# A change to a kernel

A Trainium2 kernel in raw Bass. Each change is traced through the code before it is run; then its result is given, and at the end why.

## The inputs

From the reference program:

~~~python
D_MODEL = 1024
BATCH = 1
SEQ = 512
DEPTH = 1
HEAD_DIM = 64
D_MIX = D_MODEL
A_HEADS = D_MIX // 2 // HEAD_DIM
A_KV = A_HEADS // 4
B_HEADS = D_MIX // 2 // HEAD_DIM
B_KV = B_HEADS // 4
D_A = A_HEADS * HEAD_DIM
D_B = B_HEADS * HEAD_DIM
KV_A = A_KV * HEAD_DIM
KV_B = B_KV * HEAD_DIM
N_HEADS_TOTAL = A_HEADS + B_HEADS
SWA_WINDOW = 128
ATTN_BLOCK = 128
CMP_LEN = 32
CMP_STRIDE = 16
CMP_HIDDEN = 256
SEL_LEN = 64
SEL_TOPK = 16
NSA_WINDOW = 512
NSA_Q_CHUNK = 32
N_NSA_BRANCHES = 3
N_BUCKETS = 32
MAX_DISTANCE = 128
FORCE_BONUS = 1e4
EPS = 1e-6
PROJ_SIZES = (D_A, KV_A, KV_A, D_A,
              D_B, KV_B, KV_B, KV_B, KV_B, KV_B, KV_B, D_B, B_HEADS * N_NSA_BRANCHES)
D_PROJ = sum(PROJ_SIZES)
CONV_WIDTH = D_MODEL
CONV_K = 3
RET_HEADS = 4
RET_QK_DIM = D_MODEL // RET_HEADS
RET_V_DIM = 2 * RET_QK_DIM
RET_QK = RET_HEADS * RET_QK_DIM
RET_V = RET_HEADS * RET_V_DIM
CHUNK = 128
ROPE_BASE = 10000.0
D_FF = -(-8 * D_MODEL // (3 * 256)) * 256
def setup_inputs(seed=0):
    out = dict(first_inputs(seed))
    for name, value in second_inputs(seed + 1).items():
        if name != "x":
            out[name + "_2"] = value
    return out
def setup_inputs(seed=0):
    import zlib
    import numpy as np
    out = dict(_drawn_inputs(seed))
    spreads = {}
    factors = {'b_ada': 8.0,
     'norm_gain': 3.95,
     'b_nsa_gate': 8.0,
     'q_gain_a': 8.0,
     'k_gain_a': 8.0,
     'sinks': 32.564,
     'q_gain_b': 8.0,
     'k_gain_cmp': 8.0,
     'k_gain_sel': 8.0,
     'k_gain_win': 8.0,
     'cmp_pos_k': 8.0,
     'w_cmp_k1': 3.727,
     'w_cmp_k2': 3.877,
     'rel_bias': 2.795,
     'g_ret_2': 14.527,
     'g_ffn_2': 5.334}
    for name, (base, spread) in spreads.items():
        noise = np.random.default_rng([zlib.crc32(name.encode()), seed]).standard_normal(out[name].shape)
        drawn = base * np.exp(spread * noise) if base else spread * noise
        out[name] = __import__('jax').numpy.asarray(drawn.astype(out[name].dtype))
    for name, factor in factors.items():
        out[name] = (out[name] * factor).astype(out[name].dtype)
    return out
~~~

## The kernel

This version passes the check below. Parts that the changes do not touch are left out, as marked.

~~~python
from contextlib import ExitStack
import numpy as np
import concourse.bass as bass
from concourse import mybir
F32 = mybir.dt.float32
F32R = mybir.dt.float32r
ACT = mybir.ActivationFunctionType
ALU = mybir.AluOpType
AX = mybir.AxisListType.X
P = 128
S = 512
NI = S // P
D = 1024
KT = D // P
SLOTS = 4
AHEAD = 2
HD = 64
# ... lines 18 to 24 left out
D_FF = 2816
FT = D_FF // P
# ... lines 27 to 32 left out
V_C, V_ADA, V_NORM, V_CONV, V_RET, V_MIX, V_FFN, V_FIN, V_GAIN = 0, 8, 32, 40, 64, 80, 88, 96, 104
N_VEC = 110
# ... lines 35 to 37 left out
_, U_Z, U_GB, U_WO, U_CONV, U_YA, U_QKV, U_GATE, U_YR, U_O, U_FF, U_DOWN = (
    sum(PHASE_UNITS[:n]) for n in range(len(PHASE_UNITS)))
_, O_Z, O_GB, O_WO, O_CONV, O_YA, O_QKV, O_GATE, O_YR, O_O, O_FF, O_DOWN = (
    sum(PHASE_OUTS[:n]) for n in range(len(PHASE_OUTS)))
N_OUTS = sum(PHASE_OUTS)
U_PAIRED = 18
# ... lines 44 to 47 left out
NORM_O = [O_WO, O_O, O_DOWN]
# ... lines 49 to 72 left out
        self.eng, self.sem, self.base, self.n, self.it, self.per = eng, sem, 0, 0, None, 0
# ... lines 74 to 77 left out
    def wait(self):
        v = self.base + self.n
        self.eng.wait_ge(self.sem, v if self.it is None else self.it * self.per + v)
    def begin(self, it, per, first=0):
        self.base += self.n
        self.n, self.it, self.per = 0, it, per
        self.base -= first * per
        self.first = first
    def end(self, count):
        assert self.n == self.per, (self.n, self.per)
        self.base += self.first * self.per + count * self.per
        self.n, self.it = 0, None
def at(it, per, base):
    return base if it is None else it * per + base
def hybrid_block(nc, x, c, w_ada, b_ada, norm_gain, w_in, b_nsa_gate, q_gain_a, k_gain_a, sinks,
# ... lines 93 to 98 left out
    with ExitStack() as stack:
        KB = 1024
        BASE = 16512
        def sb(name, shape, kb, dt=F32):
            return nc.alloc_sbuf_tensor_at(name, shape, dt, offset=BASE + int(kb * KB))
        def sem(name):
            return stack.enter_context(nc.semaphore(name))
# ... lines 106 to 114 left out
        col = const("columns", [P, N_VEC])
# ... lines 116 to 121 left out
        mod = const("mod", [P, 24])
# ... lines 123 to 145 left out
        decay = const("decay_logits", [P, 8])
        lg = const("log_decay", [P, 8])
        lt = const("log_decay_steps", [P, 5, 8])
# ... lines 149 to 156 left out
        R = 60
        x_t = sb("x_t", [P, KT, S], R + 131)
# ... lines 159 to 175 left out
        h_hi = sb("h_hi", [P, KT, S], R + 48, F32R)
        h_lo = sb("h_lo", [P, KT, S], R + 64, F32R)
        proj = sb("proj", [P, 24, S], R + 80)
# ... lines 179 to 187 left out
        o_tmp = sb("out_tmp", [P, S], R + 42)
# ... lines 189 to 206 stand in the diff
        strip2 = sb("strip2", [P, STRIP], R + 87)
# ... lines 208 to 226 left out
        val3 = sb("ret_val3", [P, S], 58)
# ... lines 228 to 238 stand in the diff
        act_lo = sb("act_lo", [P, FT, S], R + 44, F32R)
        y_out = sb("y_out", [P, KT, S], R + 99)
# ... lines 241 to 252 stand in the diff
                 "vt_mm vt_ev cs_mm csub_done cexp_done ctr_mm cpt_d cpt_a co_mm co_done "
                 "s_mm s_bias s_exp t_mm pt_d pt_a pv_mm comb_done arg_done sinkexp_done ytr_mm yf_done yh_done yl_done "
                 "spill_done lgexp_done delta_done af_done ah_done al_done "
                 "lgt_done strip_done rot_done qkh_done qkl_done vtr_mm vh_done vl_done rs_mm pm_done ph_done pl_done rpv_mm "
                 "hsum_done mu_mm sub_done hsq_done hssq_done rst_mm rms2_done rrs_done rbc_mm val_done rh_done rl_done "
# ... lines 258 to 288 stand in the diff
        def dve_convert(dve, it, per, u, kts=KT):
            slot = u % SLOTS
            dve.wait_ge(hi_done, at(it, per, u + 1))
            nc.vector.tensor_tensor(wlo[:, slot, 0:kts], raw[:, slot, 0:kts], whi[:, slot, 0:kts].bitcast(F32),
                                    ALU.subtract).then_inc(lo_done, 1)
        def act_out(act, it, per, u, dst, o, func, scale=1.0):
            count = at(it, per, u + 1)
            apart(act, it)
            act.wait_ge(unit_done, count)
            act.activation(dst, ps[:, o % 4], func, scale=scale).then_inc(evac, 1)
        def apart(eng, it):
            if it is not None:
                eng.wait_ge(hi_done, 1)
        def tile_of(t, it, per, n):
# ... lines 303 to 308 stand in the diff
        w_out_v = w_out[0].rearrange("(k p) n -> p k n", p=P)
        w_in2_v = w_in_2[0].rearrange("(k p) n -> p k n", p=P)
        w_ya_v = w_a_out_2[0].rearrange("(k p) n -> p k n", p=P)
        w_yr_v = w_r_out_2[0].rearrange("(k p) n -> p k n", p=P)
        w_o_v = w_o_2[0].rearrange("(k p) n -> p k n", p=P)
        w_g_v = w_ff_gate_2[0].rearrange("(k p) n -> p k n", p=P)
        w_u_v = w_ff_up_2[0].rearrange("(k p) n -> p k n", p=P)
# ... lines 316 to 319 left out
        def _(sp):
# ... lines 321 to 326 left out
            def load(it, per, u, src, kts=KT):
                slot = u % SLOTS
                if u >= SLOTS:
                    converted = at(it, per, u - 3)
                    apart(sp, it)
                    sp.wait_ge(hi_done, converted)
                    sp.wait_ge(lo_done, converted)
                sp.dma_start(raw[:, slot, 0:kts], src).then_inc(raw_in[slot], 16)
            def load_pair(u, dst, dst2, src, src2):
                if u >= SLOTS:
# ... lines 337 to 343 stand in the diff
            for u in range(4):
                load_halves(u, IN_COLS[u])
            sp.wait_ge(m["line_out"], 16)
            sp.wait_ge(m["far_done"], 1)
# ... lines 348 to 356 left out
            for u in range(16, 24):
# ... lines 358 to 360 left out
                else:
                    load(None, 0, u, w_in_v[:, :, a:a + P])
# ... lines 363 to 375 stand in the diff
                    load(it, 4, U_YA + 2 * t + 1, w_ya_v[:, :, wide((it * 2 + t) * P)])
            with sp.Fori(0, 4) as it:
# ... lines 378 to 383 left out
            with sp.Fori(0, 2) as it:
                for k in range(12):
# ... lines 386 to 390 left out
                    load(it, 12, U_GATE + k, w_in2_v[:, :, wide(cut)])
            with sp.Fori(0, 2) as it:
# ... lines 393 to 405 stand in the diff
                    kts = KT if part < 2 else FT - 2 * KT
                    load(it, 12, U_DOWN + k, w_d_v[:, 8 * part:8 * part + kts, wide(it * 512 + t * P)], kts)
            for n, i in enumerate(FIN_ORDER):
                sp.wait_ge(m["fin_a"], n + 1)
# ... lines 410 to 413 left out
        def _(pool):
# ... lines 415 to 485 left out
            def norm_rs(q):
                pool.wait_ge(nrm["ms_done"], q + 1)
                rsqrt(rstd[:], msq[:], NI).then_inc(nrm["rs_done"], 1)
# ... lines 489 to 495 stand in the diff
                   allow_small_or_imprecise_dtypes=True).then_inc(m["delta_done"], 1)
# ... lines 497 to 524 left out
        def _(act):
# ... lines 526 to 544 left out
            for k in range(KT):
                act.wait_ge(m["th_done"], k + 1)
                a.activation(h_hi[:, k], t_h[:, k], ACT.Identity, bias=mod[:, k:k + 1]).then_inc(m["hh_done"], 1)
            for n in range(8):
                act_convert(act, None, 0, n + AHEAD)
# ... lines 550 to 560 stand in the diff
                    act.wait_ge(evac, NORM_TILES[t] + 1)
                a.activation(proj[:, 20 + t % 4], proj[:, NORM_TILES[t]], ACT.Square).then_inc(m["sq_done"], 1)
            for n in range(16, 24):
# ... lines 564 to 574 left out
                if n == 22:
                    act.wait_ge(m["c1_mm"], 2)
                    for t in range(2):
                        hidden = ps[:, 7, 192 + 64 * t:256 + 64 * t].rearrange("p (g n) -> p g n", g=2)
                        a.activation(hid_v[:, t], hidden.unsqueeze(2).to_broadcast([P, 2, 4, NC_PAD]),
# ... lines 580 to 586 stand in the diff
                        act.wait_ge(m["xp_done"], 2)
# ... lines 588 to 606 left out
            for s in range(STEPS):
# ... lines 608 to 624 left out
                if n == 0 and G >= 1 and G <= N_GROUPS and (G - 1) % 3 == 0:
                    act.wait_ge(m["arg_done"], (G - 1) // 3 + 1)
                    a.activation(sink_exp[:], sink_arg[:], ACT.Exp).then_inc(m["sinkexp_done"], 1)
                for half in range(2):
                    i = tail_at(s - half - 1)
                    if i is not None:
# ... lines 631 to 662 stand in the diff
                    act_out(act, it, 4, U_YA + 2 * t, tt[:, t], O_YA + 2 * t, ACT.Sigmoid)
# ... lines 664 to 720 left out
            with act.Fori(0, 2) as it:
                for k in range(8):
                    act_convert(act, it, 8, U_YR + k + AHEAD)
                    if k % 2:
                        act_out(act, it, 8, U_YR + k, yr_t[:, (k // 2) % 2], O_YR + k // 2, ACT.Copy)
                        count = at(it, 4, k // 2 + 1)
# ... lines 727 to 753 stand in the diff
                a.activation(out_tok[:, i, 0:512], ps[:, 4 + i], ACT.Copy, scale=rstd[:, i:i + 1]).then_inc(m["fin_a"], 1)
        @block.vector
        def _(dve):
# ... lines 757 to 759 left out
            v.tensor_copy(col[:, 0:V_CONV], ps[:, 7, 0:V_CONV]).then_inc(m["col_done"], 1)
# ... lines 761 to 801 left out
            for n in range(8):
# ... lines 803 to 810 left out
                for k in (2 * n - 2, 2 * n - 1) if 1 <= n <= 4 else ():
# ... lines 812 to 814 left out
                    else:
# ... lines 816 to 818 left out
                        if k < KT - 1:
# ... lines 820 to 828 stand in the diff
                    own.wait()
# ... lines 830 to 935 left out
            for s in range(STEPS):
# ... lines 937 to 988 left out
                for half in range(2):
                    i = tail_at(s - half)
                    if i is not None:
# ... lines 992 to 995 left out
                        v.tensor_tensor(y_f[:, half], ps[:, 6 + half].rearrange("p (t d) -> p t d", t=4),
                                        proj[:, z:z + 4, i * P:(i + 1) * P], ALU.mult).then_inc(m["yf_done"], 1)
                    i = tail_at(s - half - 2)
                    if i is not None:
                        dve.wait_ge(m["yh_done"], 2 * i + half + 1)
# ... lines 1001 to 1093 stand in the diff
                    dve_convert(dve, it, 4, U_YA + 2 * t + AHEAD)
                    dve_convert(dve, it, 4, U_YA + 2 * t + 1 + AHEAD)
                    dve.wait_ge(evac, at(it, 4, O_YA + 2 * t + 2))
# ... lines 1097 to 1195 left out
            with dve.Fori(0, 2) as it:
                own.begin(it, 4)
                for k in range(8):
                    dve_convert(dve, it, 8, U_YR + k + AHEAD)
                    if k % 2:
# ... lines 1201 to 1206 left out
                        v.tensor_tensor(tile_of(m_lo, it, 4, t), mg_t[:], tile_of(m_hi, it, 4, t).bitcast(F32),
                                        ALU.subtract).then_inc(m["ml_done"], 1)
                        dve.wait_ge(m["ml_done"], at(it, 4, t + 1))
# ... lines 1210 to 1230 stand in the diff
                t, part = divmod(k, 3)
# ... lines 1232 to 1238 stand in the diff
                dve.wait_ge(m["fin_mm"], NI + n)
                v.tensor_scalar(out_tok[:, i, 512:1024], ps[:, i], rstd[:, i:i + 1], None, ALU.mult).then_inc(m["fin_d"], 1)
        @block.tensor
        def _(pe):
# ... lines 1243 to 1282 left out
            for n in range(8):
                pe_unit(pe, None, 0, n, 0, n, h_hi, h_lo, hi_sem=m["hh_done"] if n == 0 else None,
                        lo_sem=m["hl_done"] if n == 0 else None)
                if n == 3:
                    pe.wait_ge(m["vec2_in"], VEC2_DMAS * 16)
                    trans(ps[:, 7, 0:N_VEC], vec[0:N_VEC, :], N_VEC)
                    trans(ps[:, 7, P:P + 2 * CMP_T], vec2[:], 2 * CMP_T).then_inc(m["col_t"], 1)
# ... lines 1290 to 1298 stand in the diff
                    mm = pe.matmul(ps[:, 4, 8 * t + 2 * i:8 * t + 2 * i + 2], proj[:, 20 + t % 4, blk(i)], half_sel[:],
# ... lines 1300 to 1432 left out
            def norm_sums(q, scratch):
                pe.wait_ge(nrm["ss_done"], q * (KT + 1) + KT + 1)
# ... lines 1435 to 1453 stand in the diff
                    pe_unit(pe, it, 4, U_YA + 2 * t + 1, 4, O_YA + 2 * t + 1, a_hi, a_lo,
                            hi_sem=m["ah_done"] if t == 0 else None, lo_sem=m["al_done"] if t == 0 else None)
# ... lines 1456 to 1501 left out
            with pe.Fori(0, 2) as it:
                for k in range(8):
# ... lines 1504 to 1525 stand in the diff
                mm.then_inc(m["fin_mm"], 1)
            pe.wait_ge(nrm["t_done"], 2 * KT + 4)
# ... lines 1528 to 1578 left out
~~~

## The check

Each version is built for the chip and then run in the instruction-level simulator with its race detector on. The run must end, and the outputs must be finite and agree with the reference within bounds. A version can fail by a data race, a semaphore race, a deadlock, NaN or inf, wrong values, a read of memory that it has not written, or a refusal by the build. The simulator fills memory that was never written with NaN and refuses most reads of bytes that still belong to an earlier tile.

## Change 1, to the kernel above

~~~diff
--- before.py
+++ after.py
@@ -189,18 +189,21 @@
         y_f = sb("y_f", [P, 2, NI, P], R + 44)
         y_hi = sb("y_hi", [P, KT, S], R + 48, F32R)
         y_lo = sb("y_lo", [P, KT, S], R + 64, F32R)
-        g_hi = sb("g_hi", [P, KT, S], R, F32R)
-        g_lo = sb("g_lo", [P, KT, S], R + 16, F32R)
+        xg_hi = sb("x_gain_hi", [P, KT, S], R, F32R)
+        xg_lo = sb("x_gain_lo", [P, KT, S], R + 16, F32R)
+        g_hi = sb("g_hi", [P, KT, S], R + 48, F32R)
+        g_lo = sb("g_lo", [P, KT, S], R + 64, F32R)
         ya = sb("ya", [P, KT, S], R + 32)
-        conv_ev = sb("conv_evac", [P, 2, 3, S], R + 48)
-        t_g = sb("t_g", [P, KT, S], R + 60)
-        u_pad = sb("u_pad", [P, S + 2], R + 76.5)
-        conv_t = sb("conv_t", [P, S], R + 79)
-        tt = sb("temps", [P, 5, S], R + 88)
+        conv_ev = sb("conv_evac", [P, 2, 3, S], R + 32)
+        t_n = sb("t_norm", [P, 2, S], R + 44)
+        u_pad = sb("u_pad", [P, S + 2], R + 80)
+        conv_t = sb("conv_t", [P, S], R + 82.25)
+        rb = sb("rstd_rows", [P, 2, S], R + 84.5)
+        tt = sb("temps", [P, 5, S], R + 89)
         a_hi = sb("a_hi", [P, KT, S], R + 99, F32R)
         a_lo = sb("a_lo", [P, KT, S], R + 115, F32R)
-        ret = sb("ret", [P, 16, S], R + 48)
-        ret_hi = sb("ret_hi", [P, 16, S], R + 48, F32R)
+        ret = sb("ret", [P, 16, S], R)
+        ret_hi = sb("ret_hi", [P, 16, S], R, F32R)
         ret_lo = sb("ret_lo", [P, 16, S], R + 99, F32R)
         strip = sb("strip", [P, STRIP], R + 80)
         delta = sb("delta", [P, STRIP], R + 83.5)
@@ -228,11 +231,13 @@
         sig_r = sb("sigmoid_r", [P, KT, S], R + 131)
         yr_t = sb("yr_part", [P, 2, S], 56)
         mg_t = sb("merged_t", [P, S], R + 96)
-        m_hi = sb("m_hi", [P, KT, S], R, F32R)
-        m_lo = sb("m_lo", [P, KT, S], R + 16, F32R)
+        m_hi = sb("m_hi", [P, KT, S], R + 48, F32R)
+        m_lo = sb("m_lo", [P, KT, S], R + 64, F32R)
         x1_back = sb("x1_back", [P, KT, S], R + 80)
         tt_o = sb("temps_o", [P, 5, S], R + 32)
-        t_f = sb("t_f", [P, KT, S], R + 48)
+        xf_hi = sb("x_ffn_hi", [P, KT, S], R, F32R)
+        xf_lo = sb("x_ffn_lo", [P, KT, S], R + 16, F32R)
+        t_f = sb("t_f", [P, 2, S], R + 80)
         f_hi = sb("f_hi", [P, KT, S], R + 99, F32R)
         f_lo = sb("f_lo", [P, KT, S], R + 115, F32R)
         act_hi = sb("act_hi", [P, FT, S], R, F32R)
@@ -241,12 +246,11 @@
         out_tok = sb("out_tok", [P, NI, D], R)
         ps = nc.alloc_psum_tensor("ps", [P, 8, S], F32)
         raw_in = [sem(f"raw_in{s}") for s in range(SLOTS)]
-        raw_in2 = [sem(f"raw_in2_{s}") for s in range(SLOTS)]
         hi_done, lo_done = sem("hi_done"), sem("lo_done")
         unit_done = sem("unit_done")
         evac = sem("evac")
         names = ("dve_own pool_own vec_in vec2_in misc_in x_in adag_in onehot_in line_out band_in w1_in sh_in "
-                 "tab_in consts csilu_done col_t col_done x_tr x_ev sumsq_done line_mm line_ev "
+                 "tab_in consts csilu_done gate_done silu_done col_t col_done x_tr x_ev sumsq_done line_mm line_ev "
                  "rms_in rms_rs rms_bc ada_done mod_mm mod_done th_done hh_done hl_done adag_done modg_mm "
                  "band_fill sq_done st_mm hms_done hrs_done bc_mm qk_done gb_mm gb_add gb_done "
                  "xp_done c1_mm hid_done c2_mm kc_ev kcsq_done kst_mm rw_done kms_done krs_done kbc_mm kcmp_done vbd_done "
@@ -258,31 +262,34 @@
                  "back_in pool_own2 ob_done decay_done hpair_done ret_ev far_done mg_done mh_done ml_done prod_done fh_done fl_done fin_mm fin_a fin_d out_done").split()
         m = {n: sem(n) for n in names}
         ada_in = [sem(f"ada_in{k}") for k in range(KT // 2)]
-        nrm = {n: sem(n) for n in ("x_done xsq_done ss_done nst_mm ms_done rs_done nbc_mm t_done h_done l_done").split()}
+        nrm = {n: sem(n) for n in ("x_done xh_done xl_done xsq_done ss_done nst_mm ms_done rs_done nbc_mm rb_done t_done h_done l_done").split()}
         k_group0 = (ka0[:], proj[:, KC], proj[:, VC])
         def gate_of(branch):
             return gates[:].rearrange("p i (h b) -> p i h b", b=3)[:, :, :, branch]
         def pe_unit(pe, it, per, u, per_o, o, mov_hi, mov_lo, kts=KT, k0=0, first=True, last=True,
-                    hi_sem=None, lo_sem=None, base=0):
+                    hi_sem=None, lo_sem=None, base=0, last_apart=False, hi_at=None):
             slot, bank = u % SLOTS, ps[:, o % 4]
             pe.wait_ge(hi_done, at(it, per, u + 1))
             pe.wait_ge(lo_done, at(it, per, u + 1))
             if first and o >= 4:
                 pe.wait_ge(evac, at(it, per_o, o - 3))
             passes = ((whi, mov_hi, hi_sem), (wlo, mov_hi, None), (whi, mov_lo, lo_sem))
-            for n, (w, mov, ready) in enumerate(passes):
-                for k in range(kts):
-                    if ready is not None:
-                        pe.wait_ge(ready, base + k0 + k + 1)
-                    mm = pe.matmul(bank, w[:, slot, k], mov[:, k0 + k],
-                                   start=first and n == 0 and k == 0,
-                                   stop=last and n == 2 and k == kts - 1)
+            for ks in (range(kts - 1), range(kts - 1, kts)) if last_apart else (range(kts),):
+                for n, (w, mov, ready) in enumerate(passes):
+                    for k in ks:
+                        if ready is not None:
+                            pe.wait_ge(ready, base + k0 + k + 1)
+                        at_k = hi_at(k0 + k) if hi_at is not None and n < 2 else k0 + k
+                        mm = pe.matmul(bank, w[:, slot, k], mov[:, at_k],
+                                       start=first and n == 0 and k == 0,
+                                       stop=last and n == 2 and k == kts - 1)
             mm.then_inc(unit_done, 1)
+        def loads_of(u):
+            paired = len([n for n in range(u % SLOTS, min(u + 1, U_PAIRED), SLOTS)])
+            return u // SLOTS + 1 + paired
         def act_convert(act, it, per, u, kts=KT):
             slot = u % SLOTS
-            act.wait_ge(raw_in[slot], at(it, 4 * per, 16 * (u // SLOTS + 1)))
-            if u < U_PAIRED:
-                act.wait_ge(raw_in2[slot], at(it, 4 * per, 16 * (u // SLOTS + 1)))
+            act.wait_ge(raw_in[slot], at(it, 4 * per, 16 * loads_of(u)))
             if u >= SLOTS:
                 act.wait_ge(unit_done, at(it, per, u - 3))
             act.activation(whi[:, slot, 0:kts], raw[:, slot, 0:kts], ACT.Copy).then_inc(hi_done, 1)
@@ -303,6 +310,8 @@
             if it is None:
                 return t[:, n]
             return t[:, bass.ds(it * per + n, 1)].rearrange("p a n -> p (a n)")
+        def act_at(t):
+            return (t - 4) % FT
         def col_of(t, it, per, n):
             return t[:, n:n + 1] if it is None else t[:, bass.ds(it * per + n, 1)]
         w_in_v = w_in[0].rearrange("(k p) n -> p k n", p=P)
@@ -337,7 +346,7 @@
                     sp.wait_ge(hi_done, u - 3)
                     sp.wait_ge(lo_done, u - 3)
                 sp.dma_start(dst, src).then_inc(raw_in[u % SLOTS], 16)
-                sp.dma_start(dst2, src2).then_inc(raw_in2[u % SLOTS], 16)
+                sp.dma_start(dst2, src2).then_inc(raw_in[u % SLOTS], 16)
             def load_halves(u, cut):
                 r, w = raw[:, u % SLOTS], w_in_v[:, :, cut:cut + P]
                 load_pair(u, r[:, 0:4], r[:, 4:8], w[:, 0:4], w[:, 4:8])
@@ -363,13 +372,11 @@
             load(None, 0, U_GB, w_in_v[:, :, GB_COL + 24 - P:GB_COL + 24])
             def wide(n):
                 return bass.ds(n, P)
-            with sp.Fori(0, 2) as it:
-                for k in range(4):
-                    load(it, 4, U_WO + k, w_out_v[:, :, wide(it * 512 + k * P)])
-            with sp.Fori(0, 2) as it:
-                for t in range(4):
-                    for n, off in enumerate((0, 2048, 1024)):
-                        load(it, 12, U_CONV + 3 * t + n, w_in2_v[:, :, wide(it * 512 + off + t * P)])
+            for k in range(KT):
+                load(None, 0, U_WO + k, w_out_v[:, :, k * P:(k + 1) * P])
+            for t in range(KT):
+                for n, off in enumerate((0, 2048, 1024)):
+                    load(None, 0, U_CONV + 3 * t + n, w_in2_v[:, :, off + t * P:off + (t + 1) * P])
             with sp.Fori(0, 4) as it:
                 for t in range(2):
                     load(it, 4, U_YA + 2 * t, w_in2_v[:, :, wide(it * 256 + GA_COL + t * P)])
@@ -393,13 +400,11 @@
                 for k in range(8):
                     half = k % 2
                     load(it, 8, U_YR + k, w_yr_v[:, 8 * half:8 * half + 8, wide(it * 512 + (k // 2) * P)])
-            with sp.Fori(0, 2) as it:
-                for k in range(4):
-                    load(it, 4, U_O + k, w_o_v[:, :, wide(it * 512 + k * P)])
-            with sp.Fori(0, FT // 2) as it:
-                for t in range(2):
-                    load(it, 4, U_FF + 2 * t, w_g_v[:, :, wide(it * 256 + t * P)])
-                    load(it, 4, U_FF + 2 * t + 1, w_u_v[:, :, wide(it * 256 + t * P)])
+            for k in range(KT):
+                load(None, 0, U_O + k, w_o_v[:, :, k * P:(k + 1) * P])
+            for t in range(FT):
+                load(None, 0, U_FF + 2 * t, w_g_v[:, :, t * P:(t + 1) * P])
+                load(None, 0, U_FF + 2 * t + 1, w_u_v[:, :, t * P:(t + 1) * P])
             with sp.Fori(0, 2) as it:
                 for k in range(12):
                     t, part = divmod(k, 3)
@@ -489,7 +494,7 @@
             norm_rs(0)
             pool.dma_start(cos_t[:], rope_cos).then_inc(m["tab_in"], 16)
             pool.dma_start(sin_t[:], rope_sin).then_inc(m["tab_in"], 16)
-            pool.wait_ge(nrm["t_done"], KT)
+            pool.wait_ge(nrm["x_done"], KT)
             pool.dma_start(x1_dram, x_t[:]).then_inc(m["spill_done"], 16)
             pool.wait_ge(m["al_done"], 8)
             g.iota(delta[:], [[1, STRIP]], base=-(NI - 1) * P, channel_multiplier=-1,
@@ -550,11 +555,10 @@
                 if n == 7:
                     act.wait_ge(m["adag_done"], 1)
                 act_out(act, None, 0, n, proj[:, n], n, ACT.Copy)
-            with act.Fori(0, 2) as it:
-                for k in range(8, 12):
-                    act_convert(act, it, 4, k + AHEAD)
-                    act_out(act, it, 4, k, tile_of(proj, it, 4, k), k, ACT.Copy)
-            def square(t):
+            for k in range(8, 16):
+                act_convert(act, None, 0, k + AHEAD)
+                act_out(act, None, 0, k, proj[:, k], k, ACT.Copy)
+            def square_head(t):
                 if t >= 4:
                     act.wait_ge(m["st_mm"], t - 3)
                 else:
@@ -580,7 +584,7 @@
                                      ACT.Silu).then_inc(m["hid_done"], 1)
                 if n < 19:
                     for t in range(*NORM_GROUPS[n - 16]):
-                        square(t)
+                        square_head(t)
                 for t in BCAST_AT.get(n, ()):
                     act.wait_ge(m["hrs_done"], norm_group(t) + 1)
                     if t == 0:
@@ -631,32 +635,36 @@
                         act.wait_ge(m["yf_done"], 2 * i + half + 1)
                         a.activation(y_hi[:, 4 * half:4 * half + 4, i * P:(i + 1) * P], y_f[:, half],
                                      ACT.Copy).then_inc(m["yh_done"], 1)
-            def out_and_square(it, per, u, per_o, o, q, t, scale):
-                act_out(act, it, per, u, t[:, o % 2], o, ACT.Copy, scale)
-                count = at(it, per_o, q * KT + o - NORM_O[q] + 1)
-                apart(act, it)
-                act.wait_ge(nrm["x_done"], count)
-                a.activation(t[:, 2 + o % 2], tile_of(x_t, it, per_o, o - NORM_O[q]), ACT.Square).then_inc(nrm["xsq_done"], 1)
-            def round_norm(q, dst, t):
-                for k in range(KT):
-                    act.wait_ge(nrm["t_done"], q * KT + k + 1)
-                    a.activation(dst[:, k], t[:, k], ACT.Copy).then_inc(nrm["h_done"], 1)
-            with act.Fori(0, 2) as it:
-                for k in range(4):
-                    act_convert(act, it, 4, U_WO + k + AHEAD)
-                    out_and_square(it, 4, U_WO + k, 4, O_WO + k, 0, tt, col_of(mod, it, 4, 16 + k))
-            round_norm(0, g_hi, t_g)
-            act.wait_ge(m["lgt_done"], 1)
-            a.activation(lt[:, 1], lt[:, 0], ACT.Exp, scale=-1.0).then_inc(m["lgexp_done"], 1)
-            with act.Fori(0, 2) as it:
-                for t in range(4):
-                    for n in range(3):
-                        act_convert(act, it, 12, U_CONV + 3 * t + n + AHEAD)
-                        act_out(act, it, 12, U_CONV + 3 * t + n, conv_ev[:, t % 2, n], O_CONV + 3 * t + n, ACT.Copy)
-                    count = at(it, 4, t + 1)
-                    apart(act, it)
-                    act.wait_ge(m["af_done"], count)
-                    a.activation(tile_of(a_hi, it, 4, t), tt[:, t % 2], ACT.Copy).then_inc(m["ah_done"], 1)
+            def square(q, k, t, o):
+                act.wait_ge(nrm["x_done"], q * KT + k + 1)
+                a.activation(t[:, 2 + o % 2], x_t[:, k], ACT.Square).then_inc(nrm["xsq_done"], 1)
+            def gain_round(q, k, gain, dst):
+                act.wait_ge(nrm["x_done"], q * KT + k + 1)
+                a.activation(dst[:, k], x_t[:, k], ACT.Copy, scale=col[:, gain + k:gain + k + 1]).then_inc(nrm["xh_done"], 1)
+            def rows_out(q):
+                act.wait_ge(nrm["nbc_mm"], q + 1)
+                a.activation(rb[:, 0], ps[:, 5], ACT.Copy).then_inc(nrm["rb_done"], 1)
+                a.activation(rb[:, 1], ps[:, 5], ACT.Square).then_inc(nrm["rb_done"], 1)
+            def round_norm(q, k, dst, t):
+                act.wait_ge(nrm["t_done"], q * KT + k + 1)
+                a.activation(dst[:, k], t[:, k % 2], ACT.Copy).then_inc(nrm["h_done"], 1)
+            for k in range(KT):
+                act_convert(act, None, 0, U_WO + k + AHEAD)
+                act_out(act, None, 0, U_WO + k, tt[:, (O_WO + k) % 2], O_WO + k, ACT.Copy, mod[:, 16 + k:17 + k])
+                gain_round(0, k, V_MIX, xg_hi)
+                square(0, k, tt, O_WO + k)
+            for t in range(KT):
+                for n in range(3):
+                    act_convert(act, None, 0, U_CONV + 3 * t + n + AHEAD)
+                    act_out(act, None, 0, U_CONV + 3 * t + n, conv_ev[:, t % 2, n], O_CONV + 3 * t + n, ACT.Copy)
+                    if t == 0 and n == 1:
+                        rows_out(0)
+                round_norm(0, t, g_hi, t_n)
+                if t == 2:
+                    act.wait_ge(m["lgt_done"], 1)
+                    a.activation(lt[:, 1], lt[:, 0], ACT.Exp, scale=-1.0).then_inc(m["lgexp_done"], 1)
+                act.wait_ge(m["af_done"], t + 1)
+                a.activation(a_hi[:, t], tt[:, t % 2], ACT.Copy).then_inc(m["ah_done"], 1)
             with act.Fori(0, 4) as it:
                 for t in range(2):
                     act_convert(act, it, 4, U_YA + 2 * t + AHEAD)
@@ -727,27 +735,33 @@
                         apart(act, it)
                         act.wait_ge(m["mg_done"], count)
                         a.activation(tile_of(m_hi, it, 4, k // 2), mg_t[:], ACT.Copy).then_inc(m["mh_done"], 1)
-            with act.Fori(0, 2) as it:
-                for k in range(4):
-                    act_convert(act, it, 4, U_O + k + AHEAD)
-                    out_and_square(it, 4, U_O + k, 4, O_O + k, 1, tt_o, 1.0)
-            round_norm(1, f_hi, t_f)
-            with act.Fori(0, FT // 2) as it:
-                for t in range(2):
-                    act_convert(act, it, 4, U_FF + 2 * t + AHEAD)
-                    act_out(act, it, 4, U_FF + 2 * t, tt[:, t], O_FF + 2 * t, ACT.Silu)
-                    act_convert(act, it, 4, U_FF + 2 * t + 1 + AHEAD)
-                    act_out(act, it, 4, U_FF + 2 * t + 1, tt[:, 2 + t], O_FF + 2 * t + 1, ACT.Copy)
-                    count = at(it, 2, t + 1)
-                    apart(act, it)
-                    act.wait_ge(m["prod_done"], count)
-                    a.activation(tile_of(act_hi, it, 2, t), tt[:, 4], ACT.Copy).then_inc(m["fh_done"], 1)
+            for k in range(KT):
+                act_convert(act, None, 0, U_O + k + AHEAD)
+                act_out(act, None, 0, U_O + k, tt_o[:, (O_O + k) % 2], O_O + k, ACT.Copy)
+                gain_round(1, k, V_FFN, xf_hi)
+                square(1, k, tt_o, O_O + k)
+            for t in range(FT):
+                raw_t = t < 4
+                act_convert(act, None, 0, U_FF + 2 * t + AHEAD)
+                act_out(act, None, 0, U_FF + 2 * t, tt[:, t % 2], O_FF + 2 * t, ACT.Copy if raw_t else ACT.Silu)
+                act_convert(act, None, 0, U_FF + 2 * t + 1 + AHEAD)
+                act_out(act, None, 0, U_FF + 2 * t + 1, tt[:, 2 + t % 2], O_FF + 2 * t + 1, ACT.Copy)
+                if t == 0:
+                    rows_out(1)
+                if raw_t:
+                    act.wait_ge(m["gate_done"], t + 1)
+                    a.activation(tt[:, t % 2], tt[:, t % 2], ACT.Silu).then_inc(m["silu_done"], 1)
+                    round_norm(1, 2 * t, f_hi, t_f)
+                    round_norm(1, 2 * t + 1, f_hi, t_f)
+                act.wait_ge(m["prod_done"], t + 1)
+                a.activation(act_hi[:, act_at(t)], tt[:, 4], ACT.Copy).then_inc(m["fh_done"], 1)
             for k in range(24):
                 t, part = divmod(k, 3)
                 if k + AHEAD < 24:
                     act_convert(act, None, 0, U_DOWN + k + AHEAD, KT if (k + AHEAD) % 3 < 2 else FT - 2 * KT)
                 if part == 2:
-                    out_and_square(None, 0, U_DOWN + k, 0, O_DOWN + t, 2, tt, 1.0)
+                    act_out(act, None, 0, U_DOWN + k, tt[:, (O_DOWN + t) % 2], O_DOWN + t, ACT.Copy)
+                    square(2, t, tt, O_DOWN + t)
             act.wait_ge(nrm["rs_done"], 3)
             for n, i in enumerate(FIN_ORDER):
                 act.wait_ge(m["fin_mm"], n + 1 if i else 2 * NI)
@@ -820,9 +834,8 @@
                             own(ins)
                         else:
                             ins.then_inc(m["adag_done"], 1)
-            with dve.Fori(0, 2) as it:
-                for k in range(8, 12):
-                    dve_convert(dve, it, 4, k + AHEAD)
+            for k in range(8, 16):
+                dve_convert(dve, None, 0, k + AHEAD)
             def cmp_input(n):
                 if n == 0:
                     own(v.memset(xp[:], 0.0))
@@ -1001,93 +1014,102 @@
                         rows = slice(4 * half, 4 * half + 4)
                         v.tensor_tensor(y_lo[:, rows, i * P:(i + 1) * P], y_f[:, half],
                                         y_hi[:, rows, i * P:(i + 1) * P].bitcast(F32), ALU.subtract).then_inc(m["yl_done"], 1)
-            def residual(it, per, o, q, t, x_of, scaled=None):
-                dve.wait_ge(evac, at(it, per, o + 1))
+            def residual(o, q, t, x_of, scaled=None, lo=None):
+                dve.wait_ge(evac, o + 1)
                 n = o - NORM_O[q]
-                v.tensor_tensor(tile_of(x_t, it, per, n), t[:, o % 2], tile_of(x_of, it, per, n),
-                                ALU.add).then_inc(nrm["x_done"], 1)
+                v.tensor_tensor(x_t[:, n], t[:, o % 2], x_of[:, n], ALU.add).then_inc(nrm["x_done"], 1)
                 if scaled is not None:
                     dve.wait_ge(nrm["x_done"], q * KT + n + 1)
                     v.tensor_scalar(y_out[:, scaled], x_t[:, scaled], col[:, V_FIN + scaled:V_FIN + scaled + 1], None,
                                     ALU.mult).then_inc(nrm["t_done"], 1)
-                dve.wait_ge(nrm["xsq_done"], at(it, per, q * KT + n + 1))
-                if n or it is not None:
-                    dve.wait_ge(nrm["ss_done"], at(it, per, q * (KT + 1) + n + 1))
+                if lo is not None:
+                    gain, hi, dst = lo
+                    dve.wait_ge(nrm["xh_done"], q * KT + n + 1)
+                    v.scalar_tensor_tensor(out=dst[:, n], in0=x_t[:, n], scalar=col[:, gain + n:gain + n + 1],
+                                           in1=hi[:, n].bitcast(F32), op0=ALU.mult, op1=ALU.subtract).then_inc(nrm["xl_done"], 1)
+                dve.wait_ge(nrm["xsq_done"], q * KT + n + 1)
+                if n:
+                    dve.wait_ge(nrm["ss_done"], q * (KT + 1) + n + 1)
                 v.tensor_tensor(t[:, 4], t[:, 4], t[:, 2 + o % 2], ALU.add).then_inc(nrm["ss_done"], 1)
             def norm_ms(q):
                 dve.wait_ge(nrm["nst_mm"], q + 1)
                 v.tensor_scalar(msq[:], ps[:, 4, 0:NI], 1.0 / D, EPS, ALU.mult, ALU.add).then_inc(nrm["ms_done"], 1)
-            def norm(q, gain, t, lo, hi):
-                norm_ms(q)
-                dve.wait_ge(nrm["nbc_mm"], q + 1)
-                for k in range(KT):
-                    v.scalar_tensor_tensor(out=t[:, k], in0=x_t[:, k], scalar=col[:, gain + k:gain + k + 1], in1=ps[:, 5],
-                                           op0=ALU.mult, op1=ALU.mult).then_inc(nrm["t_done"], 1)
-                for k in range(KT):
-                    dve.wait_ge(nrm["h_done"], q * KT + k + 1)
-                    v.tensor_tensor(lo[:, k], t[:, k], hi[:, k].bitcast(F32), ALU.subtract).then_inc(nrm["l_done"], 1)
+            def norm_tile(q, k, gain, t):
+                if k == 0:
+                    dve.wait_ge(nrm["rb_done"], 2 * q + 2)
+                if k >= 2:
+                    dve.wait_ge(nrm["l_done"], q * KT + k - 1)
+                v.scalar_tensor_tensor(out=t[:, k % 2], in0=x_t[:, k], scalar=col[:, gain + k:gain + k + 1], in1=rb[:, 0],
+                                       op0=ALU.mult, op1=ALU.mult).then_inc(nrm["t_done"], 1)
+            def norm_rest(q, k, t, lo, hi):
+                dve.wait_ge(nrm["h_done"], q * KT + k + 1)
+                v.tensor_tensor(lo[:, k], t[:, k % 2], hi[:, k].bitcast(F32), ALU.subtract).then_inc(nrm["l_done"], 1)
             dve.wait_ge(unit_done, U_WO)
             v.memset(tt[:, 4], 0.0).then_inc(nrm["ss_done"], 1)
-            with dve.Fori(0, 2) as it:
-                for k in range(4):
-                    dve_convert(dve, it, 4, U_WO + k + AHEAD)
-                    residual(it, 4, O_WO + k, 0, tt, x_t)
-            norm(0, V_MIX, t_g, g_lo, g_hi)
-            own(v.tensor_scalar(lt[:, 0], decay[:], -1.0, None, ALU.mult))
-            own.wait()
-            own(v.tensor_tensor(lt[:, 0], lt[:, 0], decay[:], ALU.max))
-            own.wait()
-            v.tensor_copy(lt[:, 4], lt[:, 0]).then_inc(m["lgt_done"], 1)
-            dve.wait_ge(m["lgexp_done"], 1)
-            own(v.tensor_scalar(lt[:, 2], lt[:, 1], 2.0, None, ALU.add))
-            own.wait()
-            own(v.reciprocal(lt[:, 2], lt[:, 2]))
-            own.wait()
-            own(v.tensor_tensor(lt[:, 2], lt[:, 2], lt[:, 1], ALU.mult))
-            own.wait()
-            own(v.tensor_tensor(lt[:, 3], lt[:, 2], lt[:, 2], ALU.mult))
-            own(v.memset(lg[:], 1.0 / 19))
-            own.wait()
-            for n in range(17, -1, -2):
-                own(v.tensor_tensor(lg[:], lg[:], lt[:, 3], ALU.mult))
+            for k in range(KT):
+                dve_convert(dve, None, 0, U_WO + k + AHEAD)
+                residual(O_WO + k, 0, tt, x_t, lo=(V_MIX, xg_hi, xg_lo))
+            def log_decay():
+                own(v.tensor_scalar(lt[:, 0], decay[:], -1.0, None, ALU.mult))
                 own.wait()
-                own(v.tensor_scalar(lg[:], lg[:], 1.0 / n, None, ALU.add))
+                own(v.tensor_tensor(lt[:, 0], lt[:, 0], decay[:], ALU.max))
                 own.wait()
-            own(v.tensor_tensor(lg[:], lg[:], lt[:, 2], ALU.mult))
-            own(v.tensor_scalar(lt[:, 1], decay[:], 0.0, None, ALU.min))
-            own.wait()
-            own(v.scalar_tensor_tensor(out=lg[:], in0=lg[:], scalar=-2.0, in1=lt[:, 1], op0=ALU.mult, op1=ALU.add))
-            own.wait()
-            own(v.tensor_scalar(lg[:, 4:8], lg[:, 4:8], -1.0, None, ALU.mult))
+                v.tensor_copy(lt[:, 4], lt[:, 0]).then_inc(m["lgt_done"], 1)
+                dve.wait_ge(m["lgexp_done"], 1)
+                own(v.tensor_scalar(lt[:, 2], lt[:, 1], 2.0, None, ALU.add))
+                own.wait()
+                own(v.reciprocal(lt[:, 2], lt[:, 2]))
+                own.wait()
+                own(v.tensor_tensor(lt[:, 2], lt[:, 2], lt[:, 1], ALU.mult))
+                own.wait()
+                own(v.tensor_tensor(lt[:, 3], lt[:, 2], lt[:, 2], ALU.mult))
+                own(v.memset(lg[:], 1.0 / 19))
+                own.wait()
+                for n in range(17, -1, -2):
+                    own(v.tensor_tensor(lg[:], lg[:], lt[:, 3], ALU.mult))
+                    own.wait()
+                    own(v.tensor_scalar(lg[:], lg[:], 1.0 / n, None, ALU.add))
+                    own.wait()
+                own(v.tensor_tensor(lg[:], lg[:], lt[:, 2], ALU.mult))
+                own(v.tensor_scalar(lt[:, 1], decay[:], 0.0, None, ALU.min))
+                own.wait()
+                own(v.scalar_tensor_tensor(out=lg[:], in0=lg[:], scalar=-2.0, in1=lt[:, 1], op0=ALU.mult, op1=ALU.add))
+                own.wait()
+                own(v.tensor_scalar(lg[:, 4:8], lg[:, 4:8], -1.0, None, ALU.mult))
             own(v.memset(u_pad[:, 0:1], 0.0))
             own(v.memset(u_pad[:, S + 1:S + 2], 0.0))
-            with dve.Fori(0, 2) as it:
-                own.begin(it, 16)
-                for t in range(4):
-                    ev = conv_ev[:, t % 2]
-                    tap = [col_of(col, it, 4, V_CONV + 8 * n + t) for n in range(3)]
-                    dve_convert(dve, it, 12, U_CONV + 3 * t + AHEAD)
-                    dve_convert(dve, it, 12, U_CONV + 3 * t + 1 + AHEAD)
-                    dve.wait_ge(evac, at(it, 12, O_CONV + 3 * t + 2))
-                    own.wait()
-                    own(v.tensor_tensor(u_pad[:, 1:S + 1], ev[:, 0], ev[:, 1], ALU.mult))
-                    own.wait()
-                    own(v.tensor_scalar(conv_t[:], u_pad[:, 1:S + 1], tap[1], None, ALU.mult))
-                    own.wait()
-                    own(v.scalar_tensor_tensor(out=conv_t[:], in0=u_pad[:, 0:S], scalar=tap[0], in1=conv_t[:],
-                                               op0=ALU.mult, op1=ALU.add))
-                    own.wait()
-                    own(v.scalar_tensor_tensor(out=conv_t[:], in0=u_pad[:, 2:S + 2], scalar=tap[2], in1=conv_t[:],
-                                               op0=ALU.mult, op1=ALU.add))
-                    dve_convert(dve, it, 12, U_CONV + 3 * t + 2 + AHEAD)
-                    dve.wait_ge(evac, at(it, 12, O_CONV + 3 * t + 3))
-                    own.wait()
-                    v.tensor_tensor(tt[:, t % 2], conv_t[:], ev[:, 2], ALU.mult).then_inc(m["af_done"], 1)
-                    dve.wait_ge(m["ah_done"], at(it, 4, t + 1))
-                    v.tensor_tensor(tile_of(a_lo, it, 4, t), tt[:, t % 2], tile_of(a_hi, it, 4, t).bitcast(F32),
-                                    ALU.subtract).then_inc(m["al_done"], 1)
-                    dve.wait_ge(m["al_done"], at(it, 4, t + 1))
-                own.end(2)
+            for t in range(KT):
+                ev = conv_ev[:, t % 2]
+                tap = [col[:, V_CONV + 8 * n + t:V_CONV + 8 * n + t + 1] for n in range(3)]
+                dve_convert(dve, None, 0, U_CONV + 3 * t + AHEAD)
+                if t == 0:
+                    norm_ms(0)
+                dve_convert(dve, None, 0, U_CONV + 3 * t + 1 + AHEAD)
+                norm_tile(0, t, V_MIX, t_n)
+                dve.wait_ge(evac, O_CONV + 3 * t + 2)
+                own.wait()
+                own(v.tensor_tensor(conv_t[:], ev[:, 0], ev[:, 1], ALU.mult))
+                own.wait()
+                own(v.tensor_tensor(u_pad[:, 1:S + 1], conv_t[:], rb[:, 1], ALU.mult))
+                own.wait()
+                own(v.tensor_scalar(conv_t[:], u_pad[:, 1:S + 1], tap[1], None, ALU.mult))
+                own.wait()
+                own(v.scalar_tensor_tensor(out=conv_t[:], in0=u_pad[:, 0:S], scalar=tap[0], in1=conv_t[:],
+                                           op0=ALU.mult, op1=ALU.add))
+                own.wait()
+                own(v.scalar_tensor_tensor(out=conv_t[:], in0=u_pad[:, 2:S + 2], scalar=tap[2], in1=conv_t[:],
+                                           op0=ALU.mult, op1=ALU.add))
+                norm_rest(0, t, t_n, g_lo, g_hi)
+                dve_convert(dve, None, 0, U_CONV + 3 * t + 2 + AHEAD)
+                if t == 2:
+                    log_decay()
+                own.wait()
+                own(v.tensor_tensor(conv_t[:], conv_t[:], rb[:, 0], ALU.mult))
+                dve.wait_ge(evac, O_CONV + 3 * t + 3)
+                own.wait()
+                v.tensor_tensor(tt[:, t % 2], conv_t[:], ev[:, 2], ALU.mult).then_inc(m["af_done"], 1)
+                dve.wait_ge(m["ah_done"], t + 1)
+                v.tensor_tensor(a_lo[:, t], tt[:, t % 2], a_hi[:, t].bitcast(F32), ALU.subtract).then_inc(m["al_done"], 1)
             with dve.Fori(0, 4) as it:
                 own.begin(it, 2)
                 for t in range(2):
@@ -1210,21 +1232,31 @@
                 own.end(2)
             dve.wait_ge(m["back_in"], 16)
             v.memset(tt_o[:, 4], 0.0).then_inc(nrm["ss_done"], 1)
-            with dve.Fori(0, 2) as it:
-                for k in range(4):
-                    dve_convert(dve, it, 4, U_O + k + AHEAD)
-                    residual(it, 4, O_O + k, 1, tt_o, x1_back)
-            norm(1, V_FFN, t_f, f_lo, f_hi)
-            with dve.Fori(0, FT // 2) as it:
-                for t in range(2):
-                    dve_convert(dve, it, 4, U_FF + 2 * t + AHEAD)
-                    dve_convert(dve, it, 4, U_FF + 2 * t + 1 + AHEAD)
-                    dve.wait_ge(evac, at(it, 4, O_FF + 2 * t + 2))
-                    v.tensor_tensor(tt[:, 4], tt[:, t], tt[:, 2 + t], ALU.mult).then_inc(m["prod_done"], 1)
-                    dve.wait_ge(m["fh_done"], at(it, 2, t + 1))
-                    v.tensor_tensor(tile_of(act_lo, it, 2, t), tt[:, 4], tile_of(act_hi, it, 2, t).bitcast(F32),
-                                    ALU.subtract).then_inc(m["fl_done"], 1)
-                    dve.wait_ge(m["fl_done"], at(it, 2, t + 1))
+            for k in range(KT):
+                dve_convert(dve, None, 0, U_O + k + AHEAD)
+                residual(O_O + k, 1, tt_o, x1_back, lo=(V_FFN, xf_hi, xf_lo))
+            for t in range(FT):
+                raw_t = t < 4
+                dve_convert(dve, None, 0, U_FF + 2 * t + AHEAD)
+                if t == 0:
+                    norm_ms(1)
+                dve_convert(dve, None, 0, U_FF + 2 * t + 1 + AHEAD)
+                if raw_t:
+                    norm_tile(1, 2 * t, V_FFN, t_f)
+                    norm_tile(1, 2 * t + 1, V_FFN, t_f)
+                    dve.wait_ge(evac, O_FF + 2 * t + 1)
+                    v.tensor_tensor(tt[:, t % 2], tt[:, t % 2], rb[:, 0], ALU.mult).then_inc(m["gate_done"], 1)
+                    dve.wait_ge(evac, O_FF + 2 * t + 2)
+                    own(v.tensor_tensor(tt[:, 2 + t % 2], tt[:, 2 + t % 2], rb[:, 0], ALU.mult))
+                    norm_rest(1, 2 * t, t_f, f_lo, f_hi)
+                    norm_rest(1, 2 * t + 1, t_f, f_lo, f_hi)
+                    own.wait()
+                    dve.wait_ge(m["silu_done"], t + 1)
+                dve.wait_ge(evac, O_FF + 2 * t + 2)
+                v.tensor_tensor(tt[:, 4], tt[:, t % 2], tt[:, 2 + t % 2], ALU.mult).then_inc(m["prod_done"], 1)
+                dve.wait_ge(m["fh_done"], t + 1)
+                v.tensor_tensor(act_lo[:, t], tt[:, 4], act_hi[:, act_at(t)].bitcast(F32), ALU.subtract).then_inc(m["fl_done"], 1)
+                dve.wait_ge(m["fl_done"], t + 1)
             dve.wait_ge(m["fl_done"], FT)
             v.memset(tt[:, 4], 0.0).then_inc(nrm["ss_done"], 1)
             for k in range(3 * KT):
@@ -1232,7 +1264,7 @@
                 if k + AHEAD < 3 * KT:
                     dve_convert(dve, None, 0, U_DOWN + k + AHEAD, KT if (k + AHEAD) % 3 < 2 else FT - 2 * KT)
                 if part == 2:
-                    residual(None, 0, O_DOWN + t, 2, tt, x_t, scaled=t)
+                    residual(O_DOWN + t, 2, tt, x_t, scaled=t)
             norm_ms(2)
             dve.wait_ge(nrm["rs_done"], 3)
             for n, i in enumerate(FIN_ORDER):
@@ -1290,9 +1322,8 @@
                 if n == 6:
                     pe.wait_ge(m["adag_done"], 1)
                     column_sums(6, acc_g, 8).then_inc(m["modg_mm"], 1)
-            with pe.Fori(0, 2) as it:
-                for k in range(8, 12):
-                    pe_unit(pe, it, 4, k, 4, k, h_hi, h_lo)
+            for k in range(8, 16):
+                pe_unit(pe, None, 0, k, 0, k, h_hi, h_lo)
             def head_stats(t):
                 pe.wait_ge(m["sq_done"], t + 1)
                 for i in range(NI):
@@ -1435,19 +1466,20 @@
                 for i in range(NI):
                     mm = pe.matmul(ps[:, 4, i:i + 1], scratch[:, 4, blk(i)], ones1[:], start=True, stop=True)
                 mm.then_inc(nrm["nst_mm"], 1)
-            def norm(q, scratch):
-                norm_sums(q, scratch)
+            def norm_rows(q):
                 pe.wait_ge(nrm["rs_done"], q + 1)
                 rows_bc(5).then_inc(nrm["nbc_mm"], 1)
             pe.wait_ge(m["yl_done"], 2 * NI)
-            with pe.Fori(0, 2) as it:
-                for k in range(4):
-                    pe_unit(pe, it, 4, U_WO + k, 4, O_WO + k, y_hi, y_lo)
-            norm(0, tt)
-            with pe.Fori(0, 2) as it:
-                for k in range(12):
-                    pe_unit(pe, it, 12, U_CONV + k, 12, O_CONV + k, g_hi, g_lo,
-                            hi_sem=nrm["h_done"] if k == 0 else None, lo_sem=nrm["l_done"] if k == 0 else None)
+            for k in range(KT):
+                pe_unit(pe, None, 0, U_WO + k, 0, O_WO + k, y_hi, y_lo)
+            for k in range(3 * KT):
+                pe_unit(pe, None, 0, U_CONV + k, 0, O_CONV + k, xg_hi, xg_lo, hi_sem=nrm["xh_done"] if k == 0 else None,
+                        lo_sem=nrm["xl_done"] if k == 0 else None, last_apart=k == 0)
+                if k == 0:
+                    norm_sums(0, tt)
+                if k == 1:
+                    norm_rows(0)
+            pe.wait_ge(nrm["l_done"], KT)
             with pe.Fori(0, 4) as it:
                 for t in range(2):
                     pe_unit(pe, it, 4, U_YA + 2 * t, 4, O_YA + 2 * t, g_hi, g_lo)
@@ -1504,22 +1536,25 @@
                     half = k % 2
                     pe_unit(pe, it, 8, U_YR + k, 4, O_YR + k // 2, ret_hi, ret_lo, k0=8 * half, first=half == 0,
                             last=half == 1, hi_sem=m["rh_done"] if k < 2 else None, lo_sem=m["rl_done"] if k < 2 else None)
-            with pe.Fori(0, 2) as it:
-                for k in range(4):
-                    pe_unit(pe, it, 4, U_O + k, 4, O_O + k, m_hi, m_lo,
-                            hi_sem=m["mh_done"] if k == 0 else None, lo_sem=m["ml_done"] if k == 0 else None)
-            norm(1, tt_o)
-            with pe.Fori(0, FT // 2) as it:
-                for k in range(4):
-                    pe_unit(pe, it, 4, U_FF + k, 4, O_FF + k, f_hi, f_lo,
-                            hi_sem=nrm["h_done"] if k == 0 else None, lo_sem=nrm["l_done"] if k == 0 else None,
-                            base=KT)
+            for k in range(KT):
+                pe_unit(pe, None, 0, U_O + k, 0, O_O + k, m_hi, m_lo, hi_sem=m["mh_done"] if k == 0 else None,
+                        lo_sem=m["ml_done"] if k == 0 else None)
+            for k in range(2 * FT):
+                hi, lo = (xf_hi, xf_lo) if k < 8 else (f_hi, f_lo)
+                if k == 8:
+                    pe.wait_ge(nrm["l_done"], 2 * KT)
+                pe_unit(pe, None, 0, U_FF + k, 0, O_FF + k, hi, lo, hi_sem=nrm["xh_done"] if k == 0 else None,
+                        lo_sem=nrm["xl_done"] if k == 0 else None, base=KT, last_apart=k == 0)
+                if k == 0:
+                    norm_sums(1, tt_o)
+                if k == 1:
+                    norm_rows(1)
             with pe.Fori(0, 2) as it:
                 for k in range(12):
                     t, part = divmod(k, 3)
                     pe_unit(pe, it, 12, U_DOWN + k, 4, O_DOWN + t, act_hi, act_lo, KT if part < 2 else FT - 2 * KT,
                             8 * part, part == 0, part == 2, hi_sem=m["fh_done"] if k < 3 else None,
-                            lo_sem=m["fl_done"] if k < 3 else None)
+                            lo_sem=m["fl_done"] if k < 3 else None, hi_at=act_at)
             def back(half, i):
                 for k in range(4):
                     mm = trans(ps[:, 4 * (1 - half) + i, blk(k)], y_out[:, 4 * half + k, blk(i)])
~~~

### Trace

1. Inventory, in diff order.
- Layout: `xg_hi/xg_lo` at R..R+32, `g_hi/g_lo` and `m_hi/m_lo` to R+48..80, `ret` to R..R+32. `conv_ev`, `t_n`, `u_pad`, `conv_t`, `rb` and `tt` are placed anew, `xf_*` is added, `t_f` shrinks to 2 tiles.
- Semaphores: `raw_in2` goes; `gate_done silu_done xh_done xl_done rb_done` come.
- `pe_unit` gains `last_apart` and `hi_at`; `loads_of` is new.
- ACT, DVE and PE: units 8..15, WO, CONV, O and FF are unrolled; SP: WO, CONV, O and FF.
- Pool: the spill waits `x_done`.
- ACT: `gain_round`, `rows_out`, streamed `round_norm`. DVE: `lo=`, `norm_tile`, `norm_rest`, `log_decay`. FF tile t goes to `act_hi[(t-4)%22]`.

2. Can one `raw_in` serve two DMAs? For u<18, `loads_of` gives 2*(u//4+1): u=0 waits 32, u=17 waits 16*10. For u=24 (slot 0): 7+5=12; units 0,4,8,12,16 give 10, and 20 and 24 give 2, so 12. For u=18 (slot 2): 5+4=9, from four pairs and one single. Each threshold is the sum of every increment issued on that slot, and the slot is reloaded only after `hi_done` reaches u-3. No partial completion can satisfy it. In loops, per/4 loads of 16 is `4 * per`, still exact.

3. Layout in KiB from R. `conv_ev` is 6 tiles of 2, 32..44; `t_n` 44..48; `u_pad` 2056 bytes, 80..82.008; `conv_t` 82.25..84.25; `rb` 84.5..88.5; `tt` 89..99; `a_hi` 99. No pair live in the conv phase overlaps. The top stays `x_t` at R+147.

4. WO phase. `xg_hi[:,0]` is written after `x_done` 1, which needs `evac` of WO 0, and PE starts WO after `yl_done` 2*NI. Attention's PE reads of R..R+32 and the DVE work before it are finished. `y_hi` at R+48 is not touched by xg. Names of other attention buffers in R..R+32 are left out.

5. `residual` now skips the `ss_done` wait at n=0. Is the read of `t[:,4]` after the memset ordered? Between them DVE waits `xh_done` and `xsq_done`, both of which ACT raises only after `x_done`, raised by a DVE add queued behind the memset. VectorE is strict FIFO, with a semaphore round trip and several ops in between. The q=2 case had this same chain. The stale-read danger the Trainium skill describes for adjacent VectorE ops does not arise.
Other hazards: `xg_lo` reads `x_t` and `xg_hi` after `xh_done`. ACT rewrites `t[:, o%2]` at k=2 after having waited `x_done` 2, behind the k=0 read. Memset plus eight adds gives 9, the value `norm_sums(0)` waits for.

6. PE CONV unit 0: `last_apart` runs k=0..6 in three passes, then k=7. Start falls at n=0,k=0 and stop at n=2,k=7; waits go 1..8 on `xh_done` and `xl_done`, and 9..16 with base KT in FF. One start per bank, so accumulation is right.

7. Deadlock in conv t=0? PE: unit 0, sums, unit 1, rows. DVE: convert unit 2, `norm_ms`, convert unit 3, `norm_tile` waits `rb_done` 2. ACT: convert 2, out 0, convert 3, out 1, `rows_out` waits `nbc_mm` 1. Pool needs only `ms_done` 1. Unit 1 was converted during WO k=7. All proceed. DVE `norm_rest(t)` waits `h_done` t+1, which ACT gives after out 3t+2; that unit's lo part was converted at 3t+AHEAD, before `norm_rest`. ACT's convert of 3t+4 needs a load gated on conversions through 3t, and PE through 3t. It closes. At t=2 ACT waits `lgt_done` after `round_norm`, and DVE reaches `log_decay` after `norm_rest`; no cycle. t=7 is the same as a middle trip.

8. Conv hazards: every chained `conv_t` or `u_pad` op has `own.wait()` between. `t_n[:,k%2]` is rewritten after `l_done` k-1. The removed `al_done` wait protected `tt[:,t%2]`; alternate buffers plus own waits in the next trip cover reuse at t+2. ACT refills `conv_ev[:,0]` at t=2 after `af_done` 2. Arithmetic: two raw factors times `rb[:,1]`=rstd², then `rb[:,0]` for the third. Correct. `rb` comes from bank 5 by ACT, a legal PSUM read; nothing else printed uses bank 5 then.

9. `g_hi` overwrites `y_hi` at R+48: its first write follows `rows_out`, so CONV unit 1 and all WO units are complete. PE waits `l_done` KT before YA. `ya` at 32..48 covers `conv_ev` and `t_n` only after conv. Pool's `delta` at 83.5 overlaps `conv_t` and `rb`, gated by `al_done` 8, the last DVE op of conv. The spill needs only final `x_t`, eight `x_done`. Retention scratch between R+48 and R+80, if any, is left out.

10. YR: `ret` at R..32 and `m_hi` at 48 are disjoint; `m_hi` overwrites g after PE finished the g units. O: `xf_hi` overwrites `ret_hi` after the first O unit, hence after all YR. `x1_back` 80..96 against `tt` and `rb`: FF unit 0 waits `xl_done` 16 and the rows wait `ss_done` 18, both behind the last residual add.

11. FF, t=0: `act_hi[18]` at R+36..38 covers `tt_o[:,2]`, dead; `tt_o[:,4]` at 40..42 is `act_hi[20]`, written at t=2, after `norm_sums(1)`. Does t=4 destroy `xf_hi`? It writes tile 0 after units 8 and 9, and xf serves only k<8. t=21 writes tile 17 (34..36). `act_lo[18..21]` at 80..88 covers `t_f` and `rb`, last used at t=3. DOWN uses `hi_at` for passes 0 and 1 and plain index for lo, matching the writes.

12. FF order, t=0..3: ACT out gate, out up, rows at t=0, wait `gate_done`, Silu in place, round two tiles. DVE: two `norm_tile`, gate multiply, up multiply, two `norm_rest`, `own.wait()`, `silu_done`. Each wait's producer is earlier on the other queue. `norm_tile(1,2)` needs `l_done` 9, given at t=0. PE unit 8 waits `l_done` 16, given at t=3, where only units 6 and 7 are needed. Silu sees gate*rstd; correct. Counts end at 16 for `t_done`, `h_done` and `l_done`, so `2 * KT + 4` still fits.

13. Ranking: no fault follows from printed lines. The riskiest new access is `act_hi` wrapping over `xf_hi`, closed by t=4's product needing units 8 and 9. What remains is unseen buffers near R..R+32 and R+48..80. The forecast is that the version will pass.

Verdict before the run: it passes the check (chance of passing: 80 in 100).

### Result

The version passed the check. It also gave the right result on a Trainium2 chip.

## Why change 1 passed

A near version deadlocked:

~~~text
DeadlockException: Deadlock detected!
simulate(): machine quiescent with 21 timeline(s) still parked — deadlock:
  core 0 I-1137: parked on SemWait { wait: SyncWait { sync_type: semaphore, id: 195, ant_name: Some("al_done"), wait_mode: sem_ge_imm, wait_value: Some(8), wait_reg: None }, receive_overhead_ns: 35 }
  core 0 I-2051: parked on SemWait { wait: SyncWait { sync_type: semaphore, id: 196, ant_name: Some("lgt_done"), wait_mode: sem_ge_imm, wait_value: Some(1), wait_reg: None }, receive_overhead_ns: 8 }
[cut]
~~~

From that version to this one:

~~~diff
--- before.py
+++ after.py
@@ -660,8 +660,8 @@
                     if t == 0 and n == 1:
                         rows_out(0)
+                round_norm(0, t, g_hi, t_n)
                 if t == 2:
                     act.wait_ge(m["lgt_done"], 1)
                     a.activation(lt[:, 1], lt[:, 0], ACT.Exp, scale=-1.0).then_inc(m["lgexp_done"], 1)
-                round_norm(0, t, g_hi, t_n)
                 act.wait_ge(m["af_done"], t + 1)
                 a.activation(a_hi[:, t], tt[:, t % 2], ACT.Copy).then_inc(m["ah_done"], 1)
~~~

The tightest place is the conv trip t=2. DVE runs `norm_rest(0, t, t_n, g_lo, g_hi)`, which waits `h_done` 3, and only then calls `log_decay()`, whose `tensor_copy` raises `lgt_done`. ACT has the other half: `round_norm(0, t, g_hi, t_n)` raises `h_done`, and `act.wait_ge(m["lgt_done"], 1)` waits for `log_decay`. Here `round_norm` stands before the `lgt_done` wait. Its input, `t_done` 3, comes from `norm_tile`, earlier on DVE, so every wait has a producer that can be reached.

The near version had `round_norm` after that wait. ACT then stood at `lgt_done` 1 with `h_done` at 2, while DVE stood at `h_done` 3 before `log_decay`. I-2051, parked on `lgt_done` 1, is likely ACT. I-1137, parked on `al_done` 8, is likely Pool's `pool.wait_ge(m["al_done"], 8)`, a consequence. The DVE wait is not among the printed lines of the message. The rule comes from the code: each queue meets its waits in order, so two engines that each wait before raising what the other needs never move. The message confirms the halt.

The trace in hindsight. The forecast was right. Step 7 decided it: it set "ACT waits `lgt_done` after `round_norm`" against `log_decay` after `norm_rest`, the exact pair that the near version broke. Step 13 ranked another place, the `act_hi` wrap over `xf_hi`, as riskiest; the wait chain there also holds.

Step 5 is false in one remark: "The q=2 case had this same chain". The chain named was `xh_done` and `xsq_done`; q=2 has no `xh_done` wait, only the `xsq_done` part.

The `raw_in` totals (counts of 32 and 160 for u=0 and u=17, 12 and 9 DMAs for u=24 and u=18), the `u_pad` bytes and the tile wrap recount correctly. Steps 4 and 9 left open unseen buffers near R and R+48; the passing run settles those for the simulator, and the right chip result agrees.

To carry over. When normalisation work is streamed into a loop that also holds a one-off exchange between two engines, write out both queues for that very trip. Check that each engine raises what the other needs before it waits for the other's later step.
